# A change to a kernel

A Trainium2 kernel in raw Bass. Each change is traced through the code before it is run; then its result is given, and at the end why.

## The inputs

From the reference program:

~~~python
D_MODEL = 1024
BATCH = 1
SEQ = 256
DEPTH = 2
GRID_W = 64
N_FOURIER_GROUPS = 4
FOURIER_GROUP_DIM = D_MODEL // N_FOURIER_GROUPS
N_HEADS = 16
HEAD_DIM = D_MODEL // N_HEADS
WIN_H_MAX = 8
WIN_W = 16
D_FF_DENSE = 2816
N_EXPERTS = 8
TOP_K = 2
D_FF_EXPERT = 3584
MOE_BLOCK = 256
RMS_EPS = 1e-6
N_EVEN = (DEPTH + 1) // 2
N_ODD = DEPTH // 2
kernel_name = "hybrid_fnet_natten_moe_encoder"
_drawn_inputs = setup_inputs
def setup_inputs(seed: int = 0) -> dict:
    key = jax.random.key(seed)
    ks = jax.random.split(key, 20)
    def w(k, shape, fan_in):
        return jax.random.normal(k, shape, jnp.float32) * (fan_in ** -0.5)
    return {
        "x": jax.random.normal(ks[0], (BATCH, SEQ, D_MODEL), jnp.float32),
        "norm_mix": 1.0 + 0.02 * jax.random.normal(ks[1], (DEPTH, D_MODEL), jnp.float32),
        "norm_ffn": 1.0 + 0.02 * jax.random.normal(ks[2], (DEPTH, D_MODEL), jnp.float32),
        "fourier_w_in": w(ks[3], (N_EVEN, D_MODEL, D_MODEL), D_MODEL),
        "fourier_w_out": w(ks[4], (N_EVEN, D_MODEL, D_MODEL), D_MODEL),
        "nat_w_qkv": w(ks[5], (N_ODD, D_MODEL, 3 * D_MODEL), D_MODEL),
        "nat_rpb": 0.1 * jax.random.normal(ks[6], (N_ODD, N_HEADS, 2 * WIN_H_MAX - 1, 2 * WIN_W - 1), jnp.float32),
        "nat_w_o": w(ks[7], (N_ODD, D_MODEL, D_MODEL), D_MODEL),
        "ffn_w_gate": w(ks[8], (N_EVEN, D_MODEL, D_FF_DENSE), D_MODEL),
        "ffn_w_up": w(ks[9], (N_EVEN, D_MODEL, D_FF_DENSE), D_MODEL),
        "ffn_w_down": w(ks[10], (N_EVEN, D_FF_DENSE, D_MODEL), D_FF_DENSE),
        "router_w": w(ks[11], (N_ODD, D_MODEL, N_EXPERTS), D_MODEL),
        "router_b": 0.01 * jax.random.normal(ks[12], (N_ODD, N_EXPERTS), jnp.float32),
        "expert_w_gate": w(ks[13], (N_ODD, N_EXPERTS, D_MODEL, D_FF_EXPERT), D_MODEL),
        "expert_w_up": w(ks[14], (N_ODD, N_EXPERTS, D_MODEL, D_FF_EXPERT), D_MODEL),
        "expert_w_down": w(ks[15], (N_ODD, N_EXPERTS, D_FF_EXPERT, D_MODEL), D_FF_EXPERT),
        "final_norm": 1.0 + 0.02 * jax.random.normal(ks[16], (D_MODEL,), jnp.float32),
    }
def setup_inputs(seed=0):
    import zlib
    import numpy as np
    out = dict(_drawn_inputs(seed))
    spreads = {}
    factors = {'router_b': 4.34, 'final_norm': 2.865}
    for name, (base, spread) in spreads.items():
        noise = np.random.default_rng([zlib.crc32(name.encode()), seed]).standard_normal(out[name].shape)
        drawn = base * np.exp(spread * noise) if base else spread * noise
        out[name] = __import__('jax').numpy.asarray(drawn.astype(out[name].dtype))
    for name, factor in factors.items():
        out[name] = (out[name] * factor).astype(out[name].dtype)
    return out
~~~

## The kernel

This version passes the check below. Parts that the changes do not touch are left out, as marked.

~~~python
import concourse.bass as bass
from concourse import mybir
from contextlib import ExitStack
import numpy as np
P = 128
D = 1024
S = 256
NB = S // P
KD = D // P
GRID = 64
ROWS = S // GRID
WIN_W = 16
WIN_H_MAX = 8
HEADS = 16
# ... lines 15 to 18 left out
NE = 8
EPS = 1e-6
BANK = 512
# ... lines 22 to 25 left out
KROW = PIECE // D
RPB_W = 2 * WIN_W - 1
SHIFTS = 2 * ROWS - 2
# ... lines 29 to 70 left out
EXPERT, AT = expert_pieces()
PER_EXPERT = len(EXPERT)
assert PER_EXPERT % RAW == 0 and PER_EXPERT % SPLIT == 0
def expert_source(ewg, ewu, ewd, e, j):
    kind, c, half = EXPERT[j]
    v = {"gate": ewg, "up": ewu, "down": ewd}[kind][0].rearrange("e (k p) n -> p (e k) n", p=P)
    if kind == "down":
        return v[:, bass.ds(e * (FFE // P) + (BANK // P * c + KROW * half), KROW), :], KROW, D
# ... lines 79 to 85 stand in the diff
    dense += [expert_source(ewg, ewu, ewd, 0, j) for j in range(SPLIT)]
    N1 = len(dense)
    def sb(name, shape, dt=f32):
        return nc.alloc_sbuf_tensor(name, shape, dt)
# ... lines 90 to 92 left out
    h = sb("h", [P, NB, D])
    hn = sb("hn", [P, NB, D])
    gains = sb("gains", [P, 4, KD])
    mask = sb("mask", [P, GRID])
    act_hi = sb("act_hi", [P, KD, S], f32r)
    act_lo = sb("act_lo", [P, KD, S], f32r)
    ident = sb("ident", [P, P])
    sumsq = sb("sumsq", [P, 5, NB])
    rstd = sb("rstd", [P, 5, NB])
    half_power = sb("half_power", [P, NB])
    silu_g = [sb(f"silu_g{i}", [P, BANK]) for i in range(2)]
    hid = [sb(f"hid{i}", [P, BANK]) for i in range(2)]
    hidT_hi = [sb(f"hidT_hi{i}", [P, BANK], f32r) for i in range(2)]
    hidT_lo = [sb(f"hidT_lo{i}", [P, BANK], f32r) for i in range(2)]
# ... lines 107 to 115 left out
    fourier_l = bias_l + [("dft_hi", [P, NB, 3 * S], f32r), ("dft_lo", [P, NB, 3 * S], f32r),
                          ("u_hi", [P, NB, D], f32r), ("u_lo", [P, NB, D], f32r),
                          ("pt_lo", [P, PT, 2 * S], f32r), ("pt_hi", [P, PT, 2 * S], f32r)]
    attn_l = bias_l + [("qk", [P, 2, NB, BANK], f32), ("qT", [P, KD, S], f32), ("kT", [P, KD, S], f32),
# ... lines 120 to 131 stand in the diff
    arena_start = -(-nc.sbuf_base // 32) * 32
    sizes = [sum(width_of(shape) for _, shape, _ in l) for l in (fourier_l, attn_l, moe_l)]
    sb("arena", [P, max(sizes) // 4])
    fo, mo = (layout(l, arena_start) for l in (fourier_l, moe_l))
# ... lines 136 to 138 left out
    fo |= layout([("dft_raw", [P, NB, 3 * S], f32)], arena_start + sum(width_of(shape) for _, shape, _ in fourier_l[:-1]))
    bank = {n: nc.alloc_psum_tensor(f"bank_{n}", [P, BANK], f32) for n in ("G0", "G1", "U0", "U1", "Y0", "Y1", "T0", "T1")}
    G, U, Y, T = ([bank[f"{n}0"], bank[f"{n}1"]] for n in "GUYT")
    TY = [T[0], T[1], Y[0], Y[1]]
# ... lines 143 to 145 left out
    def four(bk):
        return bk[:].rearrange("p (k s) -> p k s", k=4)
    def sem(name):
        return nc.alloc_semaphore(name)
    raw_in = [sem(f"raw_in{i}") for i in range(RAW)]
    hi_made, lo_made, piece_used = sem("hi_made"), sem("lo_made"), sem("piece_used")
    s_const, s_dft, s_mask, s_rout, s_gain, s_out = (sem(f"s_{n}") for n in ("const", "dft", "mask", "rout", "gain", "out"))
    s_bias = [sem(f"s_bias{step}") for step in range(BIAS_STEPS)]
    s_x = [sem(f"s_x{c}") for c in range(2)]
    h_half, sq_done, rstd_chain, rstd_done, hn_scaled, hn_done = (sem(n) for n in (
        "h_half", "sq_done", "rstd_chain", "rstd_done", "hn_scaled", "hn_done"))
    tr_done, act_hi_done, act_lo_done = sem("tr_done"), sem("act_hi_done"), sem("act_lo_done")
    dft_hi_done, dft_lo_done, u_psum, u_hi_done, u_lo_done = (sem(n) for n in ("dft_hi_done", "dft_lo_done", "u_psum", "u_hi_done", "u_lo_done"))
    pt_psum, pt_hi_done, pt_lo_done, ft_psum, ft_hi_done, ft_lo_done, fo_psum = (sem(n) for n in (
        "pt_psum", "pt_hi_done", "pt_lo_done", "ft_psum", "ft_hi_done", "ft_lo_done", "fo_psum"))
    d_gate, d_silu, d_up, d_hid, d_hidT, d_hidT_hi, d_hidT_lo, d_down, d_added = (sem("d_" + n) for n in (
        "gate", "silu", "up", "hid", "hidT", "hidT_hi", "hidT_lo", "down", "added"))
    qkv_psum, qkv_act, qkv_dve, qkT_psum, qT_act, qT_dve = (sem(n) for n in (
# ... lines 164 to 173 stand in the diff
    DC = len(widths)
    EXPERTS = {0: (0, NE), 1: (NE, 2 * NE)}
    def piece(j, E, back=0):
        return j + 1 - back if E is None else E * PER_EXPERT + (N0 + j + 1 - back)
    def slot_of(j, E, n):
# ... lines 179 to 185 stand in the diff
    def projected(eng, first_block, c, pieces, b):
        if b < NB - 1:
            eng.wait_ge(first_block, c + 1)
        else:
            eng.wait_ge(piece_used, pieces[-1] + 1)
# ... lines 191 to 193 left out
    def _(sp):
# ... lines 195 to 213 left out
        sp.wait_ge(flag_done, 1)
# ... lines 215 to 218 left out
        for b in range(NB):
            sp.wait_ge(fin_done, b + 1)
            sp.dma_start(out[0, P * b:P * (b + 1), :], hn[:, b, :]).then_inc(s_out, 16)
        sp.wait_ge(s_out, 16 * NB)
    @block.gpsimd
    def _(pool):
        def rstds(i):
            pool.wait_ge(sq_done, NB * (i + 1))
            nc.gpsimd.tensor_scalar(rstd[:, i], sumsq[:, i], 1.0 / D, EPS, ALU.mult, ALU.add).then_inc(rstd_chain, 1)
            pool.wait_ge(rstd_chain, i + 2)
            nc.gpsimd.tensor_tensor(rstd[:, i], rstd[:, i], half_power[:], ALU.pow).then_inc(rstd_done, 1)
# ... lines 230 to 235 left out
        pool.dma_start(mo["rw"][:], router_w[0].rearrange("(k p) n -> p k n", p=P)).then_inc(s_rout, 16)
        pool.dma_start(mo["rb"][:], router_b[0:1, :].partition_broadcast(P).rearrange("p a n -> p (a n)")).then_inc(s_rout, 16)
        pool.dma_start(mo["before"][:], before_c).then_inc(s_rout, 16)
        pool.dma_start(mo["count"][:], count_c).then_inc(s_rout, 16)
        nc.gpsimd.memset(mo["ones"][:], 1.0).then_inc(ones_done, 1)
        nc.gpsimd.memset(mo["slot"][:], -1.0).then_inc(ones_done, 1)
# ... lines 242 to 250 left out
    def _(act):
        made = [0]
        def split_hi(j, E):
# ... lines 254 to 258 left out
            nc.scalar.activation(w_hi[w][:], raw[s][:], ACT.Copy).then_inc(hi_made, 1)
        def split_past(n):
            while made[0] < min(n + SPLIT, N1):
                split_hi(made[0], None)
                made[0] += 1
        whole = [(s_x[1], 16), (h_half, 2), (h_half, 4), (h_half, 6), (moe_done, 1)]
        def squares(i):
# ... lines 266 to 268 left out
            for b in range(NB):
                terms = mo["hn_hi"] if i == 3 else hn
                nc.scalar.activation(terms[:, b], h[:, b], ACT.Square, accum_out=sumsq[:, i, b:b + 1]).then_inc(sq_done, 1)
# ... lines 272 to 278 left out
        act.dma_start(ident[:], ident_c).then_inc(s_const, 16)
# ... lines 280 to 287 left out
        for c in range(2):
            split_past(at["w_in"][c][-1])
            for b in range(NB):
                projected(act, u_psum, c, at["w_in"][c], b)
                nc.scalar.activation(fo["u_hi"][:, b, BANK * c:BANK * (c + 1)], (G, U)[c][b][:], ACT.Copy,
                                     scale=rstd[:, 0, b:b + 1]).then_inc(u_hi_done, 1)
            if c == 0:
                act.wait_ge(s_dft, 16)
                nc.scalar.activation(fo["dft_hi"][:], fo["dft_raw"][:], ACT.Copy).then_inc(dft_hi_done, 1)
        for g in range(KD // 2 + 1):
            for m in (2 * g, 2 * g + 1) if g < KD // 2 else ():
# ... lines 299 to 301 left out
                nc.scalar.activation(fo["pt_hi"][:, m % PT], T[m % 2][:], ACT.Copy).then_inc(pt_hi_done, 1)
            for m in (2 * g - 2, 2 * g - 1) if g else ():
                act.wait_ge(ft_psum, m + 1)
                nc.scalar.activation(act_hi[:, m], Y[m % 2][:, :S], ACT.Copy).then_inc(ft_hi_done, 1)
        split_past(at["w_out"][0][-1] + 1)
        stream_hi(1, 0)
        split_past(at["w_out"][1][-1])
        stream_hi(1, 1)
        split_past(at["w_out"][1][-1] + 1)
        squares(1)
        def load_bias(step):
            half, rows = step // 2, HEADS * SHIFTS // 2
            r0 = rows * (step % 2)
# ... lines 315 to 322 stand in the diff
                nc.scalar.activation(hidT_hi[b][:, :widths[c]], HT(c)[b][:, :widths[c]], ACT.Copy).then_inc(d_hidT_hi, 1)
        act.wait_ge(rstd_done, 2)
        for c in range(DC):
            w = widths[c]
            split_past(at["gate"][c][-1])
            for b in range(NB):
                projected(act, d_gate, c, at["gate"][c], b)
                if c:
                    act.wait_ge(d_hid, NB * (c - 1) + b + 1)
                nc.scalar.activation(silu_g[b][:, :w], G[b][:, :w], ACT.Silu, scale=rstd[:, 1, b:b + 1]).then_inc(d_silu, 1)
            if c:
                dense_hidden_hi(c - 1)
# ... lines 335 to 344 stand in the diff
        squares(2)
        act.wait_ge(rstd_done, 3)
        act.wait_ge(bias_done, BIAS_STEPS)
        for c in range(6):
            split_past(at["qkv"][c][-1])
# ... lines 350 to 353 left out
            nc.scalar.activation(dst, (G, U)[c % 2][0][:], ACT.Copy, scale=rstd[:, 2, 0:1]).then_inc(qkv_act, 1)
            if 1 <= c < 5:
# ... lines 356 to 358 left out
                nc.scalar.activation(dst[:, m:m + 2], two((T, Y)[(c - 1) % 2][0]), ACT.Copy).then_inc(qT_act, 1)
        for i in range(HEADS + 2):
# ... lines 361 to 369 left out
            if 2 <= i < HEADS + 2:
                g = i - 2
                act.wait_ge(a_pT, g + 1)
                if g >= 2:
                    act.wait_ge(a_pv, g - 1)
                nc.scalar.activation(att["probT"][:, g % 2], T[g % 2][:], ACT.Copy).then_inc(a_pTcopy, 1)
# ... lines 376 to 386 stand in the diff
        act.wait_ge(hn_done, 2)
        for b in range(NB):
            nc.scalar.activation(mo["hn_hi"][:, b], hn[:, b], ACT.Copy, scale=rstd[:, 3, b:b + 1]).then_inc(hnr_hi, 1)
        split_past(at["wo"][1][-1] + 1)
# ... lines 391 to 400 stand in the diff
                act.wait_ge(e_hid, E * STEPS + max(c - 1, 0))
            nc.scalar.activation(silu_g[c % 2][:], G[c % 2][:], ACT.Silu).then_inc(e_silu, 1)
        def hidden_hi(E, c):
            act.wait_ge(e_hidT, E * STEPS + (c + 1))
            if c != 1:
                act.wait_ge(piece_used, piece(AT["down", c - 2, 1] if c else -1, E))
            nc.scalar.activation(hidT_hi[c % 2][:], T[c % 2][:], ACT.Copy).then_inc(e_hidT_hi, 1)
        def result_hi(E):
# ... lines 409 to 411 left out
            last.then_inc(e_yhi, 1)
# ... lines 413 to 428 left out
        act.wait_ge(flag_done, 1)
# ... lines 430 to 436 left out
    def _(dve):
        made = [0]
        chain = [0]
        def link(ins):
            chain[0] += 1
            ins.then_inc(dve_chain, 1)
            dve.wait_ge(dve_chain, chain[0])
# ... lines 444 to 447 left out
        def split_past(n):
            while made[0] < min(n + SPLIT, N1):
                split_lo(made[0], None)
                made[0] += 1
        def rest(out_, whole, hi):
            return nc.vector.tensor_tensor(out_, whole, hi.bitcast(f32), ALU.subtract)
        def rest_scaled(out_, whole, scale, hi):
            return nc.vector.scalar_tensor_tensor(out=out_, in0=whole, scalar=scale, in1=hi.bitcast(f32),
                                                  op0=ALU.mult, op1=ALU.subtract)
        def stream_lo(i, half):
            for q in (2 * half, 2 * half + 1):
                dve.wait_ge(act_hi_done, 4 * i + q + 1)
                for k in range(2):
                    kk = 2 * q + k
                    last = rest_scaled(act_lo[:, kk], two(STREAM[i][q])[:, k], gains[:, i, kk:kk + 1], act_hi[:, kk])
# ... lines 463 to 474 stand in the diff
            split_past(pieces[-1][-1] + 1)
        def mask_bias(step):
            half, rows = step // 2, HEADS * SHIFTS // 2
            p0, r0 = GRID * half, rows * (step % 2)
# ... lines 479 to 484 left out
            nc.vector.tensor_tensor(fo["bias"][p0:p0 + GRID, r0:r0 + rows], back,
                                    mask[p0:p0 + GRID].unsqueeze(1).to_broadcast(full), ALU.add).then_inc(bias_done, 1)
# ... lines 487 to 491 left out
        for c in range(2):
            split_past(at["w_in"][c][-1])
            for b in range(NB):
                dve.wait_ge(u_hi_done, NB * c + b + 1)
                cs = slice(BANK * c, BANK * (c + 1))
                rest_scaled(fo["u_lo"][:, b, cs], (G, U)[c][b][:], rstd[:, 0, b:b + 1], fo["u_hi"][:, b, cs]).then_inc(u_lo_done, 1)
            if c == 0:
                dve.wait_ge(dft_hi_done, 1)
                rest(fo["dft_lo"][:], fo["dft_raw"][:], fo["dft_hi"][:]).then_inc(dft_lo_done, 1)
        for g in range(KD // 2 + 1):
            for m in (2 * g, 2 * g + 1) if g < KD // 2 else ():
                dve.wait_ge(pt_hi_done, m + 1)
                rest(fo["pt_lo"][:, m % PT], T[m % 2][:], fo["pt_hi"][:, m % PT]).then_inc(pt_lo_done, 1)
            for m in (2 * g - 2, 2 * g - 1) if g else ():
# ... lines 506 to 517 stand in the diff
                    last = nc.vector.tensor_tensor(part, (Y, T)[b][q][:], part, ALU.add)
                last.then_inc(d_added, 1)
        dve.wait_ge(rstd_done, 2)
        for c in range(DC):
            w = widths[c]
            split_past(at["gate"][c][-1])
            if c:
                hidden_lo(c - 1)
            split_past(at["up"][c][-1])
            for b in range(NB):
                dve.wait_ge(d_silu, NB * c + b + 1)
                projected(dve, d_up, c, at["up"][c], b)
                if c:
# ... lines 531 to 551 stand in the diff
            projected(dve, qkv_psum, c, at["qkv"][c], 1)
            if 2 <= c < 4:
                dve.wait_ge(qkT_psum, 2 * (c - 1))
            dst = att["qk"][:, c % 2, 1] if c < 4 else att["v"][:, 1, BANK * (c - 4):BANK * (c - 3)]
            nc.vector.tensor_scalar(dst, (G, U)[c % 2][1][:], rstd[:, 2, 1:2], None, ALU.mult).then_inc(qkv_dve, 1)
            if 1 <= c < 5:
# ... lines 558 to 560 left out
                nc.vector.tensor_copy(dst[:, m + 2:m + 4], two((T, Y)[(c - 1) % 2][1])).then_inc(qT_dve, 1)
# ... lines 562 to 576 left out
        for i in range(HEADS):
            if i == HEADS // 2 + 4:
                outputs(0)
            if i < HEADS:
# ... lines 581 to 583 left out
                nc.vector.scalar_tensor_tensor(out=silu_g[i % 2][:].rearrange("p (n k) -> p n k", n=NB), in0=two(G[i % 2]), scalar=float(HD) ** -0.5,
                                               in1=head_bias(i), op0=ALU.mult,
                                               op1=ALU.add).then_inc(a_biased, 1)
                dve.wait_ge(a_biased, i + 1)
                nc.vector.tensor_reduce(att["neg_max"][:, i % 2], silu_g[i % 2][:].rearrange("p (b k) -> p b k", b=NB),
                                        AX.X, ALU.max, negate=True).then_inc(a_max, 1)
        outputs(1)
# ... lines 591 to 607 stand in the diff
            link(nc.vector.tensor_tensor(mo["eq"][:], mo[src][:], each_token(mo["top"][:, n]), ALU.is_equal))
            link(nc.vector.scalar_tensor_tensor(out=mo["cand"][:], in0=iota, scalar=-float(NE), in1=mo["eq"][:],
                                                op0=ALU.add, op1=ALU.mult))
            link(nc.vector.tensor_reduce(mo["idx"][:, n], mo["cand"][:], AX.X, ALU.min))
            link(nc.vector.tensor_scalar(mo["idx"][:, n], mo["idx"][:, n], float(NE), None, ALU.add))
            link(nc.vector.tensor_tensor(mo[one][:], iota, each_token(mo["idx"][:, n]), ALU.is_equal))
            if n == 0:
                link(nc.vector.scalar_tensor_tensor(out=mo["rest"][:], in0=mo["first"][:], scalar=-3e38,
# ... lines 616 to 629 stand in the diff
                last = nc.vector.tensor_scalar(mo["sel"][:, b], mo["count"][:, P * sweep:P * (sweep + 1)],
# ... lines 631 to 641 stand in the diff
            if c != 1:
                dve.wait_ge(e_hidT, E * STEPS + max(c - 1, 0))
            nc.vector.tensor_tensor(hid[c % 2][:], U[c % 2][:], silu_g[c % 2][:], ALU.mult).then_inc(e_hid, 1)
        def hidden_rest(E, c):
            dve.wait_ge(e_hidT_hi, E * STEPS + (c + 1))
            rest(hidT_lo[c % 2][:], T[c % 2][:], hidT_hi[c % 2][:]).then_inc(e_hidT_lo, 1)
        def next_selection(E, e, sweep):
            dve.wait_ge(e_selT, E + 1)
            dve.wait_ge(e_scatter, E)
            nc.vector.tensor_copy(mo["selT"][:], T[1][:, :NB * P].rearrange("p (b t) -> p b t", b=NB)).then_inc(e_selT_copy, 1)
            select(sweep, e + 1)
        def result_rest(E):
            dve.wait_ge(e_yhi, E + 1)
# ... lines 655 to 657 left out
            last.then_inc(e_ylo, 1)
        def add_result(E, e):
            dve.wait_ge(e_scatter, E + 1)
            for b in range(NB):
                for q in range(2):
                    part = h[:, b, BANK * q:BANK * (q + 1)]
# ... lines 664 to 666 left out
            last.then_inc(e_added, 1)
        def expert(E, sweep):
            e = E - NE if sweep else E
            for j, (kind, c, half) in enumerate(EXPERT):
# ... lines 671 to 674 left out
                if (kind, half) == ("up", 1):
                    hidden(E, c)
                    if c == STEPS - 1:
                        gather_lo(E + (sweep + 2))
                if (kind, c, half) == ("down", STEPS - 2, 0):
                    hidden_rest(E, STEPS - 1)
                if (kind, c, half) == ("down", STEPS - 1, 1):
                    result_rest(E)
# ... lines 683 to 691 stand in the diff
        link(nc.vector.tensor_tensor(mo["g2"][:], mo["ratio"][:], mo["g1"][:], ALU.mult))
        link(nc.vector.tensor_tensor(mo["first"][:], mo["first"][:], each_token(mo["g1"][:]), ALU.mult))
        link(nc.vector.tensor_tensor(mo["second"][:], mo["second"][:], each_token(mo["g2"][:]), ALU.mult))
        link(nc.vector.tensor_tensor(mo["weight"][:], mo["first"][:], mo["second"][:], ALU.add))
        gather_lo(1)
        with dve.Fori(*EXPERTS[0]) as E:
            expert(E, 0)
# ... lines 699 to 705 stand in the diff
                expert(E, 1)
            dve.wait_ge(e_added, 2 * NE)
        dve.wait_ge(e_added, NE)
# ... lines 709 to 711 left out
        for b in range(NB):
            nc.vector.scalar_tensor_tensor(out=hn[:, b], in0=h[:, b], scalar=rstd[:, 4, b:b + 1], in1=mo["gain"][:, 1],
                                           op0=ALU.mult, op1=ALU.mult).then_inc(fin_done, 1)
    @block.tensor
    def _(pe):
        def ready(j, E):
            pe.wait_ge(lo_made, piece(j, E))
# ... lines 719 to 721 left out
        def three(out_, xh, xl, wh, wl, start, stop):
            nc.tensor.matmul(out_, xh, wh, start=start, stop=False)
            nc.tensor.matmul(out_, xh, wl, start=False, stop=False)
            return nc.tensor.matmul(out_, xl, wh, start=False, stop=stop)
        def project(pieces, banks, width, done, before=lambda n, b: None):
            for n, j in enumerate(pieces):
# ... lines 728 to 730 left out
                for b in range(NB):
                    before(n, b)
                    for k in range(tiles):
                        kk = tiles * n + k
# ... lines 735 to 739 left out
        def transpose_stream(i, half):
            if i == 0:
                pe.wait_ge(s_x[half], 16)
            else:
                pe.wait_ge(h_half, 2 * (i - 1) + half + 1)
            for q in (2 * half, 2 * half + 1):
                for k in range(2):
                    for b in range(NB):
                        o = S * k + P * b
                        kk = 2 * q + k
                        last = nc.tensor.transpose(STREAM[i][q][:, o:o + P], h[:, b, P * kk:P * (kk + 1)], ident[:])
                last.then_inc(tr_done, 1)
        def stream_first(i):
            def before(n, b):
# ... lines 754 to 756 left out
        def stream_second(i):
            def before(n, b):
                if (n, b) == (0, 0):
                    pe.wait_ge(act_lo_done, 4 * i + 2)
                if (n, b) == (0, 1) and i > 0:
                    transpose_stream(i, 1)
                if (n, b) == (1, 0):
                    pe.wait_ge(act_lo_done, 4 * i + 4)
# ... lines 765 to 782 left out
        def channel_dft(m):
# ... lines 784 to 787 left out
            terms = [(k, part) for k in range(2) for part in range(2)]
# ... lines 789 to 799 left out
        pe.wait_ge(ft_lo_done, KD)
        project(at["w_out"][0], G, BANK, fo_psum)
        project(at["w_out"][1], U, BANK, fo_psum, stream_first(1))
        def hidden_transposes(c):
            for b in range(NB):
                pe.wait_ge(d_hid, NB * c + b + 1)
                if c and c < DC - 1:
                    pe.wait_ge(d_added, NB * c)
                for k in range(widths[c] // P):
                    last = nc.tensor.transpose(HT(c)[b][:, P * k:P * (k + 1)], hid[b][:, P * k:P * (k + 1)], ident[:])
# ... lines 810 to 817 stand in the diff
                    between()
# ... lines 819 to 824 stand in the diff
                        for q in range(2):
                            cs = slice(BANK * q, BANK * (q + 1))
                            last = three((Y, T)[b][q][:], hidT_hi[b][:, P * kk:P * (kk + 1)], hidT_lo[b][:, P * kk:P * (kk + 1)],
                                         wh[:, k, cs], wl[:, k, cs], kk == 0, kk == KROW * len(pieces) - 1)
                    if b == NB - 1:
                        last.then_inc(piece_used, 1)
                if b < NB - 1:
                    last.then_inc(d_down, 1)
# ... lines 833 to 847 stand in the diff
            if c == 0:
                project(at["gate"][0], G, widths[0], d_gate, stream_second(1))
            else:
                pe.wait_ge(d_silu, NB * c)
                project(at["gate"][c], G, widths[c], d_gate)
                hidden_transposes(c - 1)
                pe.wait_ge(d_hid, NB * c)
            project(at["up"][c], U, widths[c], d_up)
# ... lines 856 to 912 left out
        for q in range(4):
            pe.wait_ge(a_out, q // 2 + 1)
            for k in range(2):
                for b in range(NB):
                    o, kk = S * k + P * b, 2 * q + k
                    last = nc.tensor.transpose((G + T)[q][:, o:o + P], hn[:, b, P * kk:P * (kk + 1)], ident[:])
            last.then_inc(a_oT, 1)
        pe.wait_ge(a_olo, 4)
        project(at["wo"][0], G, BANK, ao_psum)
# ... lines 922 to 953 stand in the diff
                        last = three(bk[:], mo["xg_hi"][:, kk], mo["xg_lo"][:, kk], wh[:, k], wl[:, k], kk == 0, kk == KD - 1)
                    last.then_inc(piece_used, 1)
            def hidden_transposes(c):
                pe.wait_ge(e_hid, E * STEPS + (c + 1))
                if c >= 2:
                    pe.wait_ge(e_hidT_lo, E * STEPS + (c - 1))
                if c == 1:
                    pe.wait_ge(e_selT_copy, E + 1)
                for k in range(BANK // P):
                    last = nc.tensor.transpose(T[c % 2][:, P * k:P * (k + 1)], hid[c % 2][:, P * k:P * (k + 1)], ident[:])
                last.then_inc(e_hidT, 1)
            def down(c, half):
                j = AT["down", c, half]
                ready(j, E)
                if half == 0:
                    pe.wait_ge(e_hidT_lo, E * STEPS + (c + 1))
                    if c == 0:
                        pe.wait_ge(e_ylo, E)
                wh, wl = parts(j, E, KROW)
                for k in range(KROW):
                    kk = KROW * half + k
                    for q in range(2):
                        cs = slice(BANK * q, BANK * (q + 1))
                        last = three(Y[q][:], hidT_hi[c % 2][:, P * kk:P * (kk + 1)], hidT_lo[c % 2][:, P * kk:P * (kk + 1)],
                                     wh[:, k, cs], wl[:, k, cs], c == 0 and kk == 0, c == STEPS - 1 and kk == BANK // P - 1)
# ... lines 979 to 985 stand in the diff
                else:
                    pe.wait_ge(e_silu, E * STEPS + (c - 1))
                columns("gate", c, G[c % 2])
                if c == 0:
                    pe.wait_ge(e_added, E)
                    pe.wait_ge(e_sel, E + (sweep + 1))
                    for b in range(NB):
                        last = nc.tensor.transpose(T[1][:, P * b:P * (b + 1)], mo["sel"][:, b].bitcast(f32), ident[:])
                    last.then_inc(e_selT, 1)
                else:
                    hidden_transposes(c - 1)
                if c != 1:
                    pe.wait_ge(e_hid, E * STEPS + max(c - 1, 0))
                columns("up", c, U[c % 2])
                if 1 <= c < STEPS - 1:
                    down(c - 1, 0)
                    down(c - 1, 1)
            pe.wait_ge(e_sel, E + (sweep + 2))
# ... lines 1004 to 1016 stand in the diff
                    bk = T[q] if b == 0 else (G, U)[q][1]
                    nc.tensor.matmul(bk[:], mo["selT"][:, b], mo["y_hi"][:, cs], start=True, stop=False)
                    last = nc.tensor.matmul(bk[:], mo["selT"][:, b], mo["y_lo"][:, cs], start=False, stop=True)
            last.then_inc(e_scatter, 1)
# ... lines 1021 to 1026 stand in the diff
        over = pe.value_load(mo["flag"][0:1, 0:1], min_val=0, max_val=1)
        with pe.If(over):
# ... lines 1029 to 1034 stand in the diff
_INS = ["x", "norm_mix", "norm_ffn", "fourier_w_in", "fourier_w_out", "nat_w_qkv", "nat_w_o",
        "ffn_w_gate", "ffn_w_up", "ffn_w_down", "router_w", "router_b", "expert_w_gate", "expert_w_up",
        "expert_w_down", "final_norm"]
_OUTS = [((1, S, D), "float32")]
def shape_constants():
    turn = 2 * np.pi * (np.outer(np.arange(S), np.arange(S)) % S) / S
    cos, sin = np.cos(turn) / np.sqrt(S), np.sin(turn) / np.sqrt(S)
    dft = np.concatenate([cos, sin, -sin], 1).astype(np.float32)
# ... lines 1043 to 1045 left out
    before = np.triu(np.ones((P, P), np.float32), 1)
# ... lines 1047 to 1054 left out
    for half in range(2):
# ... lines 1056 to 1068 left out
~~~

## The check

Each version is built for the chip and then run in the instruction-level simulator with its race detector on. The run must end, and the outputs must be finite and agree with the reference within bounds. A version can fail by a data race, a semaphore race, a deadlock, NaN or inf, wrong values, a read of memory that it has not written, or a refusal by the build. The simulator fills memory that was never written with NaN and refuses most reads of bytes that still belong to an earlier tile.

## Change 1, to the kernel above

~~~diff
--- before.py
+++ after.py
@@ -79,7 +79,7 @@
     return v[:, bass.ds(e * KD + KH * half, KH), BANK * c:BANK * (c + 1)], KH, BANK
 def trunk(nc, x, norm_mix, norm_ffn, w_in, w_out, w_qkv, w_o, ffg, ffu, ffd, router_w, router_b,
           ewg, ewu, ewd, final_norm, gains_c, slide_c, dft_c, mask_c, ident_c, before_c, count_c, out):
-    f32, f32r, i32 = mybir.dt.float32, mybir.dt.float32r, mybir.dt.int32
+    f32, f32r, bf16, i32 = mybir.dt.float32, mybir.dt.float32r, mybir.dt.bfloat16, mybir.dt.int32
     ALU, ACT, AX = mybir.AluOpType, mybir.ActivationFunctionType, mybir.AxisListType
     dense, at, widths = dense_pieces(w_in[0], w_out[0], ffg[0], ffu[0], ffd[0], w_qkv[0], w_o[0])
     N0 = len(dense)
@@ -120,12 +120,12 @@
                        ("v", [P, NB, D], f32), ("probT", [P, 2, NB * S], f32), ("neg_max", [P, 2, NB], f32),
                        ("p_sum", [P, NB, HEADS], f32), ("p_inv", [P, NB, HEADS], f32)]
     moe_l = [("gain", [P, 2, D], f32), ("hn_hi", [P, NB, D], f32r), ("hn_lo", [P, NB, D], f32r), ("xg_hi", [P, KD, P], f32r),
-             ("xg_lo", [P, KD, P], f32r), ("y_hi", [P, D], f32r), ("y_lo", [P, D], f32r), ("sel", [P, NB, P], f32r),
+             ("xg_lo", [P, KD, P], f32r), ("y_hi", [P, D], f32r), ("y_lo", [P, D], f32r), ("xg", [P, D], f32), ("sel", [P, NB, P], f32r),
              ("selT", [P, NB, P], f32r), ("rw", [P, KD, NE], f32), ("rw_hi", [P, KD, NE], f32r),
              ("rw_lo", [P, KD, NE], f32r), ("rb", [P, NE], f32), ("count", [P, S], f32), ("before", [P, P], f32),
-             ("ones", [P, P], f32), ("logit", [P, NB, NE], f32), ("top", [P, 2, NB], f32), ("eq", [P, NB, NE], f32),
+             ("ones", [P, P], bf16), ("before_h", [P, P], bf16), ("logitT", [P, S], f32), ("logit", [P, NB, NE], f32), ("top", [P, 2, NB], f32), ("eq", [P, NB, NE], f32),
              ("cand", [P, NB, NE], f32), ("idx", [P, 2, NB], f32), ("first", [P, NB, NE], f32),
-             ("second", [P, NB, NE], f32), ("rest", [P, NB, NE], f32), ("used", [P, NB, NE], f32),
+             ("second", [P, NB, NE], f32), ("rest", [P, NB, NE], f32), ("used", [P, NB, NE], bf16),
              ("gap", [P, NB], f32), ("ratio", [P, NB], f32), ("den", [P, NB], f32), ("g1", [P, NB], f32),
              ("g2", [P, NB], f32), ("weight", [P, NB, NE], f32), ("slot", [P, NB, 2 * NE], f32),
              ("most", [P, 1], f32), ("flag", [P, 1], i32)]
@@ -164,10 +164,10 @@
         "qkv_psum", "qkv_act", "qkv_dve", "qkT_psum", "qT_act", "qT_dve"))
     bias_done, a_score, a_biased, a_max, a_exp, a_inv, a_pT, a_pTcopy, a_pv, a_out, a_oT, a_ohi, a_olo, ao_psum = (sem(n) for n in (
         "bias_done", "a_score", "a_biased", "a_max", "a_exp", "a_inv", "a_pT", "a_pTcopy", "a_pv", "a_out", "a_oT", "a_ohi", "a_olo", "ao_psum"))
-    hnr_hi, hnr_lo, rw_hi_done, rw_lo_done, ones_done, logit_psum, gap_done, ratio_done, used_done, rank_psum, flag_done, dve_chain = (sem(n) for n in (
-        "hnr_hi", "hnr_lo", "rw_hi_done", "rw_lo_done", "ones_done", "logit_psum", "gap_done", "ratio_done", "used_done", "rank_psum", "flag_done", "dve_chain"))
-    e_silu, e_hid, e_hidT, e_hidT_hi, e_hidT_lo, e_selT, e_selT_copy, e_sel, e_gather, e_xhi, e_xlo, e_yhi, e_ylo, e_scatter, e_added = (
-        sem("e_" + n) for n in ("silu", "hid", "hidT", "hidT_hi", "hidT_lo", "selT", "selT_copy",
+    logitT_done, before_done, hnr_hi, hnr_lo, rw_hi_done, rw_lo_done, ones_done, logit_psum, gap_done, ratio_done, used_done, rank_psum, flag_done, dve_chain = (sem(n) for n in (
+        "logitT_done", "before_done", "hnr_hi", "hnr_lo", "rw_hi_done", "rw_lo_done", "ones_done", "logit_psum", "gap_done", "ratio_done", "used_done", "rank_psum", "flag_done", "dve_chain"))
+    e_xg_act, e_xg_dve, e_xT, e_silu, e_hid, e_hidT, e_hidT_hi, e_hidT_lo, e_selT, e_selT_copy, e_sel, e_gather, e_xhi, e_xlo, e_yhi, e_ylo, e_scatter, e_added = (
+        sem("e_" + n) for n in ("xg_act", "xg_dve", "xT", "silu", "hid", "hidT", "hidT_hi", "hidT_lo", "selT", "selT_copy",
                                 "sel", "gather", "xhi", "xlo", "yhi", "ylo", "scatter", "added"))
     moe_done, fin_done = sem("moe_done"), sem("fin_done")
     NLAST = at["wo"][-1][-1]
@@ -179,7 +179,7 @@
         return (j if E is None else N0 + j) % n
     def has_before(j, E, back):
         return E is not None or j >= back
-    STREAM = [TY, TY, [U[0], U[1], T[0], Y[0]], TY]
+    STREAM = [TY, TY, TY, TY]
     OB = [U, Y]
     def HT(c):
         return G if c == DC - 1 else T
@@ -315,8 +315,8 @@
             src = slide_c[half, r0:r0 + rows, 0:GRID]
             src = bass.AP(src.tensor, src.offset, [[1, GRID], [SLIDE, rows], [1, GRID]])
             act.dma_start(bias_raw[GRID * half:GRID * (half + 1), r0:r0 + rows], src).then_inc(s_bias[step], 16)
-        def dense_hidden_hi(c):
-            for b in range(NB):
+        def dense_hidden_hi(c, blocks=range(NB)):
+            for b in blocks:
                 act.wait_ge(d_hidT, NB * c + b + 1)
                 if c:
                     projected(act, d_down, c - 1, at["down"][c - 1], b)
@@ -335,10 +335,14 @@
             split_past(at["up"][c][-1])
             if c < BIAS_STEPS:
                 load_bias(c)
-            if c:
+            if 0 < c < DC - 1:
                 split_past(at["down"][c - 1][-1])
-        dense_hidden_hi(DC - 1)
-        split_past(at["down"][-1][-1])
+        n = at["down"][-1][-1]
+        split_past(n - 2)
+        dense_hidden_hi(DC - 1, [0])
+        split_past(n - 1)
+        dense_hidden_hi(DC - 1, [1])
+        split_past(n)
         stream_hi(2, 0)
         stream_hi(2, 1)
         split_past(at["down"][-1][-1] + 1)
@@ -376,11 +380,11 @@
         for q in range(4):
             act.wait_ge(a_oT, q + 1)
             nc.scalar.activation(act_hi[:, 2 * q:2 * q + 2], two((G + T)[q]), ACT.Copy).then_inc(a_ohi, 1)
-        split_past(at["wo"][0][-1] + 1)
+        split_past(at["wo"][0][-1])
         act.wait_ge(s_rout, 64)
         nc.scalar.activation(mo["rw_hi"][:], mo["rw"][:], ACT.Copy).then_inc(rw_hi_done, 1)
+        split_past(at["wo"][0][-1] + 1)
         stream_hi(3, 0)
-        split_past(at["wo"][1][-1])
         stream_hi(3, 1)
         squares(3)
         act.wait_ge(rstd_done, 4)
@@ -391,10 +395,11 @@
         act.wait_ge(gap_done, 1)
         nc.scalar.activation(mo["ratio"][:], mo["gap"][:], ACT.Exp).then_inc(ratio_done, 1)
         def gather_hi(E1):
-            act.wait_ge(e_gather, E1)
+            act.wait_ge(e_gather, 2 * E1 - 1)
+            nc.scalar.activation(mo["xg"][:, :BANK], G[1][:], ACT.Copy).then_inc(e_xg_act, 1)
             for q in range(2):
-                last = nc.scalar.activation(mo["xg_hi"][:, 4 * q:4 * q + 4], four((G, U)[q][1]), ACT.Copy)
-            last.then_inc(e_xhi, 1)
+                act.wait_ge(e_xT, 2 * E1 - 1 + q)
+                nc.scalar.activation(mo["xg_hi"][:, 4 * q:4 * q + 4], four((G, U)[q][1]), ACT.Copy).then_inc(e_xhi, 1)
         def silu(E, c):
             act.wait_ge(piece_used, piece(AT["gate", c, 1], E))
             if c != 1:
@@ -463,12 +468,16 @@
                 last.then_inc(act_lo_done, 1)
         def add_projection(pieces, psum, i):
             for c in range(2):
-                split_past(pieces[c][-1])
+                if c == 0 or i == 1:
+                    split_past(pieces[c][-1])
                 for b in range(NB):
                     projected(dve, psum, c, pieces[c], b)
                     part = h[:, b, BANK * c:BANK * (c + 1)]
                     last = nc.vector.tensor_tensor(part, (G, U)[c][b][:], part, ALU.add)
                 last.then_inc(h_half, 1)
+                if c == 0 and i == 3:
+                    dve.wait_ge(rw_hi_done, 1)
+                    rest(mo["rw_lo"][:], mo["rw"][:], mo["rw_hi"][:]).then_inc(rw_lo_done, 1)
                 if c == 0:
                     split_past(pieces[0][-1] + 1)
                 stream_lo(i, c)
@@ -506,12 +515,12 @@
                 dve.wait_ge(ft_hi_done, m + 1)
                 rest(act_lo[:, m], Y[m % 2][:, :S], act_hi[:, m]).then_inc(ft_lo_done, 1)
         add_projection(at["w_out"], fo_psum, 1)
-        def hidden_lo(c):
-            for b in range(NB):
+        def hidden_lo(c, blocks=range(NB)):
+            for b in blocks:
                 dve.wait_ge(d_hidT_hi, NB * c + b + 1)
                 rest(hidT_lo[b][:, :widths[c]], HT(c)[b][:, :widths[c]], hidT_hi[b][:, :widths[c]]).then_inc(d_hidT_lo, 1)
-        def add_down(c):
-            for b in range(NB):
+        def add_down(c, blocks=range(NB)):
+            for b in blocks:
                 projected(dve, d_down, c, at["down"][c], b)
                 for q in range(2):
                     part = h[:, b, BANK * q:BANK * (q + 1)]
@@ -531,21 +540,26 @@
                     dve.wait_ge(d_hidT, NB * (c - 1) + b + 1)
                 nc.vector.scalar_tensor_tensor(out=hid[b][:, :w], in0=U[b][:, :w], scalar=rstd[:, 1, b:b + 1],
                                                in1=silu_g[b][:, :w], op0=ALU.mult, op1=ALU.mult).then_inc(d_hid, 1)
-            if c:
+            if 0 < c < DC - 1:
                 split_past(at["down"][c - 1][-1])
                 add_down(c - 1)
                 if c <= BIAS_STEPS:
                     mask_bias(c - 1)
-        hidden_lo(DC - 1)
-        split_past(at["down"][-1][-1])
+        n = at["down"][-1][-1]
+        split_past(n - 2)
+        add_down(DC - 2, [0])
+        hidden_lo(DC - 1, [0])
+        hidden_lo(DC - 1, [1])
+        add_down(DC - 2, [1])
+        split_past(n - 1)
         for q in range(2):
             projected(dve, d_down, DC - 1, at["down"][-1], q)
             for b in range(NB):
                 part = h[:, b, BANK * q:BANK * (q + 1)]
-                last = nc.vector.tensor_tensor(part, (Y, T)[b][q][:], part, ALU.add)
+                last = nc.vector.tensor_tensor(part, (Y, U)[b][q][:], part, ALU.add)
             last.then_inc(h_half, 1)
             stream_lo(2, q)
-        split_past(at["down"][-1][-1] + 1)
+        split_past(n + 1)
         dve.wait_ge(rstd_done, 3)
         for c in range(6):
             split_past(at["qkv"][c][-1])
@@ -591,17 +605,22 @@
         for q in range(4):
             dve.wait_ge(a_ohi, q + 1)
             rest(act_lo[:, 2 * q:2 * q + 2], two((G + T)[q]), act_hi[:, 2 * q:2 * q + 2]).then_inc(a_olo, 1)
-        dve.wait_ge(rw_hi_done, 1)
-        rest(mo["rw_lo"][:], mo["rw"][:], mo["rw_hi"][:]).then_inc(rw_lo_done, 1)
         add_projection(at["wo"], ao_psum, 3)
+        dve.wait_ge(s_rout, 64)
+        nc.vector.tensor_copy(mo["before_h"][:], mo["before"][:]).then_inc(before_done, 1)
+        dve.wait_ge(logit_psum, 1)
+        nc.vector.tensor_copy(mo["logitT"][:NE], G[0][:NE, :S]).then_inc(logitT_done, 1)
+        def token_rest(b):
+            dve.wait_ge(hnr_hi, b + 1)
+            rest_scaled(mo["hn_lo"][:, b], hn[:, b], rstd[:, 3, b:b + 1], mo["hn_hi"][:, b]).then_inc(hnr_lo, 1)
         dve.wait_ge(rstd_done, 4)
-        dve.wait_ge(logit_psum, 1)
+        dve.wait_ge(logit_psum, 2)
         full = [P, NB, NE]
         def each_token(t):
             return t.unsqueeze(2).to_broadcast(full)
         iota = mo["count"][:, 0:NE].unsqueeze(1).to_broadcast(full)
         for b in range(NB):
-            link(nc.vector.scalar_tensor_tensor(out=mo["logit"][:, b], in0=G[0][:, NE * b:NE * (b + 1)], scalar=rstd[:, 3, b:b + 1],
+            link(nc.vector.scalar_tensor_tensor(out=mo["logit"][:, b], in0=G[1][:, NE * b:NE * (b + 1)], scalar=rstd[:, 3, b:b + 1],
                                                 in1=mo["rb"][:], op0=ALU.mult, op1=ALU.add))
         for n, (src, one) in enumerate((("logit", "first"), ("rest", "second"))):
             link(nc.vector.tensor_reduce(mo["top"][:, n], mo[src][:], AX.X, ALU.max))
@@ -616,14 +635,16 @@
                                                     in1=mo["logit"][:], op0=ALU.mult, op1=ALU.add))
         nc.vector.tensor_tensor(mo["used"][:], mo["first"][:], mo["second"][:], ALU.add).then_inc(used_done, 1)
         nc.vector.tensor_tensor(mo["gap"][:], mo["top"][:, 1], mo["top"][:, 0], ALU.subtract).then_inc(gap_done, 1)
+        token_rest(0)
+        token_rest(1)
         dve.wait_ge(used_done, 1)
         dve.wait_ge(rank_psum, 1)
         dve.wait_ge(ones_done, 2)
         slots = mo["slot"][:, :, 0:NE]
-        link(nc.vector.scalar_tensor_tensor(out=slots, in0=G[1][:, 0:NB * NE].rearrange("p (b e) -> p b e", b=NB),
+        link(nc.vector.scalar_tensor_tensor(out=slots, in0=U[1][:, 0:NB * NE].rearrange("p (b e) -> p b e", b=NB),
                                             scalar=1.0, in1=mo["used"][:], op0=ALU.add, op1=ALU.mult))
         link(nc.vector.tensor_scalar(slots, slots, -1.0, None, ALU.add))
-        link(nc.vector.tensor_reduce(mo["most"][:], G[1][:, NB * NE:(NB + 1) * NE], AX.X, ALU.max))
+        link(nc.vector.tensor_reduce(mo["most"][:], U[1][:, NB * NE:(NB + 1) * NE], AX.X, ALU.max))
         nc.vector.tensor_scalar(mo["flag"][:], mo["most"][:], float(P), None, ALU.is_gt).then_inc(flag_done, 1)
         def select(sweep, e):
             for b in range(NB):
@@ -631,11 +652,11 @@
                                                mo["slot"][:, b, bass.ds(e, 1)], None, ALU.is_equal)
             last.then_inc(e_sel, 1)
         def gather_lo(E1):
-            dve.wait_ge(e_xhi, E1)
+            dve.wait_ge(e_gather, 2 * E1)
+            nc.vector.tensor_copy(mo["xg"][:, BANK:], U[1][:]).then_inc(e_xg_dve, 1)
             for q in range(2):
-                last = rest(mo["xg_lo"][:, 4 * q:4 * q + 4], four((G, U)[q][1]),
-                            mo["xg_hi"][:, 4 * q:4 * q + 4])
-            last.then_inc(e_xlo, 1)
+                dve.wait_ge(e_xhi, 2 * E1 - 1 + q)
+                rest(mo["xg_lo"][:, 4 * q:4 * q + 4], four((G, U)[q][1]), mo["xg_hi"][:, 4 * q:4 * q + 4]).then_inc(e_xlo, 1)
         def hidden(E, c):
             dve.wait_ge(e_silu, E * STEPS + (c + 1))
             dve.wait_ge(piece_used, piece(AT["up", c, 1], E))
@@ -683,9 +704,6 @@
                     add_result(E, e)
                 split_lo(j + SPLIT, E)
         select(0, 0)
-        for b in range(NB):
-            dve.wait_ge(hnr_hi, b + 1)
-            rest_scaled(mo["hn_lo"][:, b], hn[:, b], rstd[:, 3, b:b + 1], mo["hn_hi"][:, b]).then_inc(hnr_lo, 1)
         dve.wait_ge(ratio_done, 1)
         link(nc.vector.tensor_scalar(mo["den"][:], mo["ratio"][:], 1.0, None, ALU.add))
         link(nc.vector.reciprocal(mo["g1"][:], mo["den"][:]))
@@ -699,7 +717,7 @@
         dve.wait_ge(flag_done, 1)
         over = dve.value_load(mo["flag"][0:1, 0:1], min_val=0, max_val=1)
         with dve.If(over):
-            dve.wait_ge(e_gather, NE + 1)
+            dve.wait_ge(e_gather, 2 * (NE + 1))
             select(1, 0)
             gather_lo(NE + 2)
             with dve.Fori(*EXPERTS[1]) as E:
@@ -810,8 +828,6 @@
                 last.then_inc(d_hidT, 1)
         def down(c, between=lambda: None):
             pieces = at["down"][c]
-            for j in pieces:
-                ready(j, None)
             pe.wait_ge(d_hidT_lo, NB * (c + 1))
             for b in range(NB):
                 if b:
@@ -819,6 +835,8 @@
                 if c:
                     pe.wait_ge(d_added, NB * (c - 1) + b + 1)
                 for n, j in enumerate(pieces):
+                    if b == 0:
+                        ready(j, None)
                     wh, wl = parts(j, None, KROW)
                     for k in range(KROW):
                         kk = KROW * n + k
@@ -833,15 +851,16 @@
         def last_down():
             (j,) = at["down"][DC - 1]
             ready(j, None)
-            pe.wait_ge(d_hidT_lo, NB * DC)
-            pe.wait_ge(d_added, NB * (DC - 1))
+            pe.wait_ge(d_added, NB * (DC - 2) + 1)
             wh, wl = parts(j, None, KROW)
             for q in range(2):
                 for b in range(NB):
                     if (q, b) == (1, 1):
                         transpose_stream(2, 0)
+                    if q == 0:
+                        pe.wait_ge(d_hidT_lo, NB * (DC - 1) + b + 1)
                     for k in range(KROW):
-                        last = three((Y, T)[b][q][:], hidT_hi[b][:, P * k:P * (k + 1)], hidT_lo[b][:, P * k:P * (k + 1)],
+                        last = three((Y, U)[b][q][:], hidT_hi[b][:, P * k:P * (k + 1)], hidT_lo[b][:, P * k:P * (k + 1)],
                                      wh[:, k, BANK * q:BANK * (q + 1)], wl[:, k, BANK * q:BANK * (q + 1)], k == 0, k == KROW - 1)
                 last.then_inc((d_down, piece_used)[q], 1)
         for c in range(DC):
@@ -922,32 +941,44 @@
         project(at["wo"][1], U, BANK, ao_psum, stream_first(3))
         transpose_stream(3, 1)
         pe.wait_ge(rw_lo_done, 1)
-        pe.wait_ge(act_lo_done, 4 * 3 + 4)
+        for k in range(KD):
+            pe.wait_ge(act_lo_done, 4 * 3 + k // 2 + 1)
+            last = three(G[0][:NE, :S], mo["rw_hi"][:, k], mo["rw_lo"][:, k], act_hi[:, k], act_lo[:, k], k == 0, k == KD - 1)
+        last.then_inc(logit_psum, 1)
+        pe.wait_ge(logitT_done, 1)
         for b in range(NB):
-            for k in range(KD):
-                last = three(G[0][:, NE * b:NE * (b + 1)], act_hi[:, k, P * b:P * (b + 1)], act_lo[:, k, P * b:P * (b + 1)],
-                             mo["rw_hi"][:, k], mo["rw_lo"][:, k], k == 0, k == KD - 1)
+            last = nc.tensor.transpose(G[1][:, NE * b:NE * (b + 1)], mo["logitT"][:NE, P * b:P * (b + 1)], ident[:NE, :NE])
         last.then_inc(logit_psum, 1)
         pe.wait_ge(used_done, 1)
+        pe.wait_ge(before_done, 1)
         pe.wait_ge(ones_done, 2)
-        pe.wait_ge(s_rout, 64)
-        used = mo["used"]
-        nc.tensor.matmul(G[1][:, 0:NE], mo["before"][:], used[:, 0], start=True, stop=True)
-        nc.tensor.matmul(G[1][:, NE:2 * NE], mo["ones"][:], used[:, 0], start=True, stop=False)
-        nc.tensor.matmul(G[1][:, NE:2 * NE], mo["before"][:], used[:, 1], start=False, stop=True)
-        nc.tensor.matmul(G[1][:, 2 * NE:3 * NE], mo["ones"][:], used[:, 0], start=True, stop=False)
-        nc.tensor.matmul(G[1][:, 2 * NE:3 * NE], mo["ones"][:], used[:, 1], start=False, stop=True).then_inc(rank_psum, 1)
+        used = mo["used"][:].rearrange("p b e -> p (b e)")
+        nc.tensor.matmul(U[1][:, 0:NE], mo["before_h"][:], used[:, 0:NE], start=True, stop=True)
+        nc.tensor.matmul(U[1][:, NE:2 * NE], mo["before_h"][:], used[:, NE:2 * NE], start=True, stop=False)
+        nc.tensor.matmul(U[1][:, NE:2 * NE], mo["ones"][:], used[:, 0:NE], start=False, stop=True)
+        nc.tensor.matmul(U[1][:, 2 * NE:3 * NE], mo["ones"][:], used[:, 0:NE], start=True, stop=False)
+        nc.tensor.matmul(U[1][:, 2 * NE:3 * NE], mo["ones"][:], used[:, NE:2 * NE], start=False, stop=True).then_inc(rank_psum, 1)
         def gather():
-            for k in range(KD):
-                o = (G, U)[k // 4][1][:, P * (k % 4):P * (k % 4 + 1)]
-                for n, (b, part) in enumerate([(b, part) for b in range(NB) for part in ("hn_hi", "hn_lo")]):
-                    last = nc.tensor.matmul(o, mo[part][:, b, P * k:P * (k + 1)], mo["sel"][:, b], start=(n == 0), stop=(n == 3))
-            last.then_inc(e_gather, 1)
+            for q in range(2):
+                terms = [(b, part) for b in range(NB) for part in ("hn_hi", "hn_lo")]
+                for n, (b, part) in enumerate(terms):
+                    last = nc.tensor.matmul((G, U)[q][1][:], mo["sel"][:, b], mo[part][:, b, BANK * q:BANK * (q + 1)],
+                                            start=(n == 0), stop=(n == len(terms) - 1))
+                last.then_inc(e_gather, 1)
+        def transpose_tokens(E1):
+            for q in range(2):
+                pe.wait_ge((e_xg_act, e_xg_dve)[q], E1)
+                for k in range(4):
+                    kk = 4 * q + k
+                    last = nc.tensor.transpose((G, U)[q][1][:, P * k:P * (k + 1)], mo["xg"][:, P * kk:P * (kk + 1)], ident[:])
+                last.then_inc(e_xT, 1)
         def expert(E, sweep):
             def columns(kind, c, bk):
                 for half in range(2):
                     j = AT[kind, c, half]
                     ready(j, E)
+                    if (kind, c) == ("gate", 0):
+                        pe.wait_ge(e_xlo, 2 * (E + sweep) + half + 1)
                     wh, wl = parts(j, E, KH)
                     for k in range(KH):
                         kk = KH * half + k
@@ -979,7 +1010,6 @@
                 last.then_inc(piece_used, 1)
             for c in range(STEPS):
                 if c == 0:
-                    pe.wait_ge(e_xlo, E + (sweep + 1))
                     pe.wait_ge(e_silu, E * STEPS)
                 elif c == 1:
                     pe.wait_ge(e_added, E)
@@ -1004,13 +1034,14 @@
             pe.wait_ge(e_hid, E * STEPS + (STEPS - 1))
             gather()
             down(STEPS - 2, 0)
+            transpose_tokens(E + (sweep + 2))
             hidden_transposes(STEPS - 1)
             down(STEPS - 2, 1)
             down(STEPS - 1, 0)
             down(STEPS - 1, 1)
             pe.wait_ge(e_ylo, E + 1)
             pe.wait_ge(e_selT_copy, E + 1)
-            pe.wait_ge(e_xlo, E + (sweep + 2))
+            pe.wait_ge(e_xlo, 2 * (E + (sweep + 2)))
             for b in range(NB):
                 for q in range(2):
                     cs = slice(BANK * q, BANK * (q + 1))
@@ -1021,6 +1052,7 @@
         pe.wait_ge(hnr_lo, NB)
         pe.wait_ge(e_sel, 1)
         gather()
+        transpose_tokens(1)
         with pe.Fori(*EXPERTS[0]) as E:
             expert(E, 0)
         pe.wait_ge(flag_done, 1)
@@ -1029,6 +1061,7 @@
             pe.wait_ge(e_added, NE)
             pe.wait_ge(e_sel, NE + 2)
             gather()
+            transpose_tokens(NE + 2)
             with pe.Fori(*EXPERTS[1]) as E:
                 expert(E, 1)
     block.__exit__(None, None, None)
~~~

### Trace

1. Hunks in order.
   - `bf16` is added.
   - `moe_l` gains `xg` (4096 B), `before_h` and `logitT`. `ones` and `used` become bf16.
   - New semaphores are `logitT_done`, `before_done`, `e_xg_act`, `e_xg_dve` and `e_xT`.
   - `STREAM[2]` becomes `TY`.
   - ACT: `dense_hidden_hi` takes blocks, the tail splits are staged, `rw_hi` moves, and `gather_hi` is rewritten.
   - DVE: `add_projection` drops one split and hosts `rw_lo`. `hidden_lo` and `add_down` take blocks. The last down reads `(Y, U)`.
   - DVE routing: `before_h`, `logitT`, `token_rest`; ranks come from U[1]; `gather_lo` is rewritten and waits are doubled.
   - PE: `ready` moves into the piece loop of `down`. `last_down` changes its waits and banks, and the transposed logits, bf16 ranks, the token-major gather and `transpose_tokens` are new.

2. Dense tail banks. FF 2816 in columns of 512 gives DC = 6, and the last width is 256. `last_down` writes Y[0], U[0], Y[1], U[1].
   - It waits `d_added >= NB * (DC - 2) + 1` = 9, which is column 4, block 0. That block's add reads both Y banks, so Y is free.
   - U was last read by the DVE op that increments `d_hid`. `hidden_transposes(5)` waits `d_hid` 11 and 12, and its output feeds `hidT`, on which `last_down` depends. U is free.
   - T[0] and T[1] still hold block 1 of column 4. `transpose_stream(2, 0)` overwrites them at (1,1), but waits `h_half` 3. DVE increments that after `add_down(DC - 2, [1])`. Closed.
   - Half 1 overwrites Y[0] and Y[1], and waits `h_half` 4, after both were read.
   - Readiness for the qkv products passes through `act_lo_done` 10 and 12, after the U reads.

3. `hidT` reuse. Could ACT overwrite `hidT_hi[0]` during `down(4)`? `projected(act, d_down, c - 1, ...)` with c = 5, b = 0 waits `d_down` 5, the end of block 0. Block 1 waits `piece_used` past the last piece. `last_down` waits `d_hidT_lo` 11 for b = 0 and 12 for b = 1. Both blocks are protected.

4. Does the reordering deadlock? Let n be the last down piece; column 4 uses n-2 and n-1.
   - DVE: `split_past(n - 2)`, then `add_down(4,[0])` on `d_down` 5, then `hidden_lo` 0 and 1.
   - PE reaches `d_down` 5 without those results: `down(4)` needs `d_added` 7 and 8, already supplied by column 3.
   - ACT's `split_past(n - 1)` needs piece n-2 used, and its block 1 needs piece n-1 used. PE produces both in its block 1.
   - DVE's `split_past(n - 1)` makes pieces through n-2+SPLIT. The first qkv piece n+1 therefore needs SPLIT at least 3 if the transposes of half 1 sit inside its projection.
   - SPLIT's value is left out. PER_EXPERT is 7 x 6 = 42, so 3 is admissible and the printed lines do not establish a failure.

5. Bias steps. Does dropping `mask_bias` at c = 5 lose one? `step // 2` and `step % 2` cover two halves by two row groups, so four steps, masked at c = 1..4. `0 < c < DC - 1` keeps 1..4.

6. `wo`. With m the last piece of column 0, the last split before column 1 reaches m+SPLIT, and column 1 needs m+2. SPLIT of 2 suffices. ACT makes `rw_hi` after `s_rout` 64 without needing DVE's column 0, so DVE's new wait cannot cycle. PE waits `rw_lo_done` later.

7. Logits. `three(G[0][:NE, :S], rw_hi, rw_lo, act_hi, act_lo)` gives [8,256]. k = 0 waits 13, k = 3 waits 14, k = 7 waits 16, matching one increment per two tiles. G[0] was read before `act_lo_done` 13. DVE copies rows 0..7, and two transposes of [8,128] with `ident[:NE, :NE]` fill G[1] columns 0..15. `logit_psum` 2 precedes the reads. The second transpose may clear written-bits, but nothing accumulates there. The rstd scale stays per token. All values are written first.

8. Ranks. 0 and 1 are exact in bf16. `before_h` is written after `s_rout` 64 and gated by `before_done`; `ones` is gated by `ones_done` 2. In U[1], each second term follows its own start immediately, and a later start clears bits and not data, as the Trainium skill's PSUM page states. The sums match the former ones. U[1] was last read before `used_done`.

9. Gather. out = sel.T @ hn is [slot, 512] per bank, two banks.
   - e_gather counts: E1 = 1 gives 1 and 2, E1 = 5 gives 9 and 10, E1 = 9 gives 17 and 18. ACT waits 2E1-1 and DVE waits 2E1.
   - The transposes wait `e_xg_act` and `e_xg_dve` at E1 before overwriting G[1] and U[1]. `xg` is rewritten only after the next gather, which PE issues after the transposes; matmuls complete in program order by the Trainium skill's TensorE page.
   - `e_xT` 2E1-1+q, `e_xhi` and `e_xlo` match. At E = 0 the gate waits `e_xlo` 1 then 2. At sweep 1, E = 8, it waits 19 and 20, while E1 = 10 yields exactly 20.
   - `xg_hi` is overwritten after `e_xT`, which follows every column product of that expert. Scatter waits 2(E+sweep+2), so it cannot destroy the transposes early.

10. DVE blocks in `gather_lo` at up(6,1), index j, while PE now runs `down(5,0)` before the transposes. That product needs piece j+1. Splits reach j-1+SPLIT, so 2 suffices. It also needs `e_hidT_lo` for c = 5; DVE's and ACT's placement of it is left out. Nothing printed puts it after the gather.

11. Arena. Entries after `y_lo` shift by 4 KiB, with 1.5 KiB more before `logit`. With bias 24 KiB first, kT spans 40..48 KiB and v 48..56; `rw` moves from 42 to 46 KiB, and `ones` and `slot` now cross into v. Does the pool wait for all attention readers before writing them? Those waits are among the omitted lines 230-235. ACT and DVE writes there come after `a_oT`, when v is finished. The size stays near 52 KiB, under the roughly 60 KiB of the attention layout, so no growth.

12. `token_rest` waits `hnr_hi`, made by ACT before its `gap_done` wait. DVE has already incremented `gap_done`. `hnr_lo` precedes gather. No cycle.

13. Every printed path closes. The riskiest new access is PE's token transpose over G[1] and U[1] while they hold gathered rows, closed by `pe.wait_ge((e_xg_act, e_xg_dve)[q], E1)`. Residual risk is the pool's early writes at shifted arena offsets, then split depth. The forecast is a pass.

Verdict before the run: it passes the check (chance of passing: 75 in 100).

### Result

The version failed with a data race.

~~~text
RaceCondition: Single-core race (core 0)
READ(h) without proper synchronization with prior op WRITE(h) which is DVE instruction #129, but this READ is only synchronized with DVE instructions through #128.
Prior Instruction I-2376 : DVE TensorTensor wait:S[piece_used]>=40 out=[dt.float32@h_set+1024:[[2048, 128], [1, 512]]] in=[dt.float32@bank_T0_set:[[512, 128], [1, 512]], dt.float32@h_set+1024:[[2048, 128], [1, 512]]] op=AluOpType.add 
Current Instruction I-2382 : DVE TensorTensor out=[dt.float32@h_set+1024:[[2048, 128], [1, 512]]] in=[dt.float32@bank_U0_set:[[512, 128], [1, 512]], dt.float32@h_set+1024:[[2048, 128], [1, 512]]] op=AluOpType.add  update:S[h_half]++1
~~~

## Trying a fix

DVE reads `h` at offset 1024, block 1's first half, for the (`Y`, `U`) add from `bank_U0` while its own earlier `bank_T0` add, #129, is not known to be complete. `add_down(DC - 2, [1])` issues that write after `hidden_lo(DC - 1, [1])`. The wait just before the (`Y`, `U`) adds, `projected(dve, d_down, DC - 1, ...)`, needs `d_down` 6, before which `last_down` waits only `d_added` 9 and `d_hidT_lo` 12. The latter is DVE's `hidden_lo`, issued just ahead: hence #128. The change set this off by lowering PE's `d_added` wait from 10 to `NB * (DC - 2) + 1`. It is enough here that DVE see its own tenth `d_added`, raised by the block's later add. A wait on DVE supplies it and leaves `last_down` free to start early; restoring PE's wait would undo that overlap.

~~~diff
--- before.py
+++ after.py
@@ -553,4 +553,5 @@
         add_down(DC - 2, [1])
         split_past(n - 1)
+        dve.wait_ge(d_added, NB * (DC - 1))
         for q in range(2):
             projected(dve, d_down, DC - 1, at["down"][-1], q)
~~~

Five columns with two blocks each raise `d_added` to exactly 10, all before this wait in DVE order, so it is reachable and adds no cycle. It covers both halves of block 1. Block 0 was already ordered through PE's wait for 9. The remaining risk lies past the stopped run: if SPLIT is below 3, the shorter split before the last down may starve the qkv projection, and the rewritten routing and gather have not been tested yet. Chance of passing: 80 in 100.

The patched version passed the check.

The run confirms that the DVE wait removes the race and that the rest of the change meets the check; the patched version was not run on a chip. The patch cures the fault and keeps PE's early start. A wait just before block 1's first add would also do. "Waits only `d_added` 9 and `d_hidT_lo` 12" is false: `last_down` also waits for `d_hidT_lo` 11 and, in `ready`, for `lo_made`.

## Why change 1 failed

The deciding rule, from the message and the Trainium skill's VectorE page, is that queue order alone does not make a same-engine read-after-write safe.

Before the change two PE waits carried the order: the wait for `NB * (DC - 1)`, and the one for `NB * DC` on `d_hidT_lo`, because `hidden_lo(DC - 1)` then followed the whole of `add_down(DC - 2)`. Lowering the first was not enough alone; issuing `hidden_lo` for block 1 ahead of that block's adds emptied the second.

On a chip, harm is unlikely: at least two DVE adds lie between the pair (block 1, q = 1, and the Y0 add of block 0), and that page measured one intervening op as enough. The checker gives no such credit. Chip behaviour of this kernel: not run.

The trace in hindsight. Step 2 missed it. It checked the lowered wait, `NB * (DC - 2) + 1` = 9, only for who frees Y, U and T. It closed T with "DVE increments that after `add_down(DC - 2, [1])`", which concerns only PE's overwrite of T and not DVE's own next read of `h`. It never asked what else the old value 10 protected.

Step 4 listed the DVE order as far as `hidden_lo` 0 and 1, left out the block 1 adds that follow, and tested the order only for deadlock. Step 13's "Every printed path closes" was therefore false. The trace's counts of 9, 11, 12, 19 and 20 recount correctly, and the patched version passed with the rest of the change in place.

To carry over. When another engine's wait is lowered, or work is moved after the increment it waits for, list the same-engine read-after-write pairs (here in-place adds into `h`) whose order came back through that wait. Check that a completion wait still covers each.
